# A change to a kernel

A Trainium2 kernel in raw Bass. Each change is traced through the code before it is run; then its result is given, and at the end why.

## The inputs

From the reference program:

~~~python
D_MODEL = 1024
BATCH = 1
SEQ = 256
DEPTH = 1
HEAD_DIM = 64
NSA_HEADS = 8
NSA_GROUPS = 2
NSA_REP = NSA_HEADS // NSA_GROUPS
CMP_BLOCK = 32
CMP_STRIDE = 16
CMP_HIDDEN = 256
SEL_BLOCK = 64
SEL_TOPK = 16
NSA_WINDOW = 512
NSA_QBLOCK = 128
SWA_HEADS = 8
SWA_KV_HEADS = 2
SWA_REP = SWA_HEADS // SWA_KV_HEADS
SWA_WINDOW = 128
SWA_QBLOCK = 128
D_FF = 4 * D_MODEL
NUM_BUCKETS = 32
MAX_DISTANCE = 1024
N_BIAS_HEADS = NSA_HEADS + SWA_HEADS
RMS_EPS = 1e-6
NSA_Q_DIM = NSA_HEADS * HEAD_DIM
NSA_KV_DIM = NSA_GROUPS * HEAD_DIM
SWA_Q_DIM = SWA_HEADS * HEAD_DIM
SWA_KV_DIM = SWA_KV_HEADS * HEAD_DIM
IN_SIZES = (NSA_Q_DIM,) + (NSA_KV_DIM,) * 6 + (3 * NSA_HEADS, SWA_Q_DIM, SWA_KV_DIM, SWA_KV_DIM, D_MODEL, D_MODEL)
IN_DIM = int(sum(IN_SIZES))
IN_OFFSETS = tuple(int(o) for o in np.cumsum(IN_SIZES)[:-1])
DEPTH_2 = 2
N_A_LAYERS = DEPTH_2 // 2
N_B_LAYERS = DEPTH_2 - N_A_LAYERS
POOL_WINDOWS = (2, 4, 8, 16)
N_POOL_GROUPS = len(POOL_WINDOWS)
HEAD_DIM_2 = 128
def setup_inputs(seed=0):
    out = dict(first_inputs(seed))
    for name, value in second_inputs(seed + 1).items():
        if name != "x":
            out[name + "_2"] = value
    return out
def setup_inputs(seed=0):
    import zlib
    import numpy as np
    out = dict(_drawn_inputs(seed))
    spreads = {}
    factors = {'attn_sinks': 6.858, 'kv_norm_2': 4.908, 'k_norm_2': 8.0, 'q_norm_2': 8.0}
    for name, (base, spread) in spreads.items():
        noise = np.random.default_rng([zlib.crc32(name.encode()), seed]).standard_normal(out[name].shape)
        drawn = base * np.exp(spread * noise) if base else spread * noise
        out[name] = jnp.asarray(drawn.astype(out[name].dtype))
    for name, factor in factors.items():
        out[name] = (out[name] * factor).astype(out[name].dtype)
    return out
~~~

## The kernel

This version passes the check below. Parts that the changes do not touch are left out, as marked.

~~~python
from contextlib import ExitStack
import math
import numpy as np
import concourse.bass as bass
from concourse import mybir
F32 = mybir.dt.float32
F32R = mybir.dt.float32r
ALU = mybir.AluOpType
ACT = mybir.ActivationFunctionType
AX = mybir.AxisListType
P = 128
T = 256
D = 1024
KT = D // P
# ... lines 15 to 23 left out
NMOD = 20
MLP_N = FF // 512
FFN_N = FF2 // 256
# ... lines 27 to 29 left out
START = {}
N_SLOTS = 0
for _n, _w in STAGES:
    START[_n] = N_SLOTS
# ... lines 34 to 38 left out
FFN_ORDER = [("g", 0, 0), ("g", 0, 1)]
# ... lines 40 to 42 left out
FFN_AT = {key: at for at, key in enumerate(FFN_ORDER)}
# ... lines 44 to 47 left out
MLP_AT = {key: at for at, key in enumerate(MLP_ORDER)}
# ... lines 49 to 158 left out
def build(nc, A, cst_dram, onehot_dram, dmask_dram, band_dram, bias_dram, out):
    with ExitStack() as ctx:
        def sb(name, shape, dt=F32):
            return ctx.enter_context(nc.sbuf_tensor(name, shape, dt))
        def sem(name):
            return ctx.enter_context(nc.semaphore(name))
# ... lines 165 to 176 left out
        mix = sb("mix", [P, 2048])
# ... lines 178 to 181 left out
        mods = sb("mods", [P, NMOD, KT])
        scal = sb("scal", [P, 8, KT])
# ... lines 184 to 194 left out
        bank = [ctx.enter_context(nc.psum_tensor(f"bank{i}", [P, 512], F32)) for i in range(8)]
        def const(name):
            return cst[:, CST[name][0]:CST[name][1]]
        ident, ones = const("ident"), const("ones")
        SA = {"ffn0": 0, "ffn1": 2, "kv": 3, "ffn2": 4, "moba": 5, "ffn3": 6}
        def cols(buf, a, *dims):
            n = int(np.prod(dims))
            v = buf[:, a:a + n]
            if len(dims) == 2:
                return v.rearrange("p (a b) -> p a b", a=dims[0])
            if len(dims) == 3:
                return v.rearrange("p (a b c) -> p a b c", a=dims[0], b=dims[1])
            return v
        gates = cols(wide, 0, 2, 2048)
        qn = cols(arena, 0, 4, T)
        qs = cols(arena, 1024, 4, T)
        o_swa = qs
        kT = cols(arena, 2048, 3, T)
        vv = cols(arena, 2816, 3, 2, P)
        kvr = cols(arena, 3584, 2, T)
        kvx = cols(arena, 4096, 2, 2, T)
        vcs = arena[0:16, 5120:5248].rearrange("p (g d) -> p g d", g=2)
        w2 = cols(arena, 5248, 2, 2, HD)
        cmpE = cols(acc[:, 1, :], 0, 2, 8, 16)
        blk = cols(mix, 0, 2, 480)
        bparts = [hsplit[:, 0:996], hsplit[:, 996:1992]]
        hrow = cols(mix, 1024, 2, T)[0:30]
        vrows = cols(mix, 0, 4, P)
        onehot = mix[0:32, 512:896]
        dmask = mix[0:16, 896:1280]
        relb = mix[0:32, 1280:1296]
        bvec = mix[0:16, 1600:1984]
        bias_nsa = cols(acc[:, 2, :], 0, NH, T)
        bias_swa = [cols(arena, 3584, 6, T), cols(cst, CST["cos"][0], 2, T)]
        prob1 = [mix[:, 386 * i:386 * i + 386] for i in range(4)]
        prob1T = [mix[:, 1544:1928], turned1[:]]
        prob = [mix[:, 384 * i:384 * i + 384] for i in range(3)]
        probT = [mix[:, 1152 + 384 * i:1536 + 384 * i] for i in range(2)]
        pcT = full[0:NCMP, :, :]
        mix_t = cols(mix, 0, 2, D)
        wide_t = cols(wide, 0, 2, D)
        def xs_of(e):
            return mix_t if e else wide_t
        act_g = cols(mix, 0, 2, 256)
        hf2 = cols(mix, 512, 2, 256)
        hf5 = cols(mix, 0, 2, 512)
        full2 = cols(mix, 0, KT, T)
# ... lines 242 to 247 stand in the diff
        k2 = cols(wide, 0, KT, T)
        v2 = cols(wide, 2048, 2, D)
        q2 = cols(arena, 0, KT, T)
        k_t = cols(arena, 0, 2, D)
        q_t = cols(arena, 2048, 2, D)
        q_raw, q_junk = (cols(ada[:, i, :], 0, 2, D) for i in range(2))
        turned_t = full[:].rearrange("p k n -> p (k n)").rearrange("p (t c) -> p t c", t=2)
        gain_rows = cols(turned1, 0, 2, P)
# ... lines 256 to 268 left out
        f_ready = sem("f_ready")
# ... lines 270 to 273 left out
        lo_done = sem("lo_done")
        pe_done = sem("pe_done")
# ... lines 276 to 331 left out
        o_lo = sem("o_lo")
# ... lines 333 to 335 left out
        y_hi = sem("y_hi")
        y_lo = sem("y_lo")
        g_act = sem("g_act")
        h_full = sem("h_full")
# ... lines 340 to 345 stand in the diff
        v2_taken = sem("v2_taken")
        k_taken = sem("k_taken")
        k_rotated = sem("k_rotated")
        k_turned = sem("k_turned")
# ... lines 350 to 356 left out
        dve_own = sem("dve_own")
# ... lines 358 to 365 left out
        QUERY_SLOTS = {0: (0, 0), 1: (0, 1), 3: (1304, 0), 4: (1304, 1)}
# ... lines 367 to 402 left out
        GATE_PARTS = {}
# ... lines 404 to 410 left out
        PIECE0 = {"mlp": 0, "ffn0": 2 * MLP_N, "ffn1": 2 * MLP_N + FFN_N, "ffn2": 2 * MLP_N + 2 * FFN_N,
                  "ffn3": 2 * MLP_N + 3 * FFN_N}
        PIECE_SLOT = [START["mlp"] + MLP_AT["d", i, q] for i in range(MLP_N) for q in range(2)]
# ... lines 414 to 425 left out
        def wait_f(eng, v, t, c):
            if t == 1 and c == 1:
                eng.wait_ge(pe_done, F_END[v])
            else:
                eng.wait_ge(f_ready, 3 * (v - 1) + 2 * t + c + 1)
        @block.sync
        def _(sp):
            def slot(n, view, src):
                if before(n):
                    sp.wait_ge(lo_done, before(n))
# ... lines 436 to 454 left out
            sp.dma_start(ident, cst_dram[:, 0:P]).then_inc(cst_in, 16)
            for t in range(2):
                sp.dma_start(xt[:, t, :], A["x"][0, t * P:(t + 1) * P, :]).then_inc(x_in[t], 16)
            for n in range(8):
                if n in QUERY_SLOTS:
                    c0, q = QUERY_SLOTS[n]
# ... lines 461 to 468 left out
            for n in range(8):
                c0 = q2_ + 512 * (n // 2)
                slot(G + n, v4, w_in[:, 4 * (n % 2):4 * (n % 2) + 4, c0:c0 + 512])
            pair_jobs = list(PAIR_JOBS.values())
            def up(n):
                s = UP + n
                w = A["w_up_nsa" if n % 2 else "w_up_swa"][0].rearrange("(g t d) c -> g d t c", g=2, d=HD)
                c0 = 512 * (n // 2)
                sp.wait_ge(lo_done, before(s))
                sp.dma_start(v4(raw, s)[0:HD], w[0][:, :, c0:c0 + 512]).then_inc(loaded[ring(s)], 16)
                sp.dma_start(v4(raw, s)[HD:P], w[1][:, :, c0:c0 + 512]).then_inc(loaded[ring(s)], 16)
# ... lines 480 to 501 left out
            def ffn(name):
                layer, sub = ffn_layer[name]
                wi = A["ffn_w_in_2"][layer, sub].rearrange("(k p) (a f) -> p k a f", p=P, a=2)
                wo = A["ffn_w_out_2"][layer, sub].rearrange("(k p) c -> p k c", p=P)
                for at, (kind, i, q) in enumerate(FFN_ORDER):
# ... lines 507 to 510 left out
                    sp.wait_ge(lo_done, before(n))
# ... lines 512 to 520 left out
            for n in range(8):
                c0, h = 512 * (n // 2), n % 2
# ... lines 523 to 599 left out
        def _(pe):
# ... lines 601 to 622 left out
            def piece(n):
                if n in PIECES_AT:
                    pe.wait_ge(mods_done, PIECES_AT[n])
                    partition_sum(PIECES_AT[n])
            def window(v, part):
                for r in WINDOW.get((v, part), ()):
                    if v != 4 and r and r == WINDOW.get((v, 0), WINDOW[v, part])[0]:
                        pe.wait_ge(mods_done, r)
                    partition_sum(r)
            def window_taken(v):
                pe.wait_ge(mods_done, max(WINDOW[w][-1] for w in WINDOW if w[0] == v) + 1)
            def turn_u(e, t):
                for c in range(2):
                    pe.wait_ge(u0_ready, 4 * turned(e) + 2 * t + c + 1)
                    for k in range(4):
                        ins = nc.tensor.transpose(bank[2 * t + c][:, k * P:(k + 1) * P],
                                                  xs_of(e)[:, t, 512 * c + k * P:512 * c + (k + 1) * P], ident)
                    ins.then_inc(u_turned, 1)
            def keep_busy(count, o):
# ... lines 642 to 651 stand in the diff
                    keep_busy(8, bank[3])
                if e in (5, 7):
                    keep_busy(10 if e == 5 else 14, bank[3 if e == 7 else 6])
                for t in range(2):
                    for q in range(2):
                        pe.wait_ge(lo_done, n + q + 1)
                        pe.wait_ge(u_lo, 4 * e + 2 * t + q + 1)
                        for k in range(4):
                            ins = u_part(o[t][:], n + q, 4 * q + k, k, t, q == 0 and k == 0, q == 1 and k == 3)
                        if t == 1:
                            ins.then_inc(pe_done, 1)
                        if t == 0 and q == 0:
# ... lines 664 to 674 stand in the diff
                pe.wait_ge(h_full, 2 * (chunk + 1))
                if p:
                    pe.wait_ge(h_lo, p)
                for k in range(2):
                    for t in range(2):
# ... lines 680 to 685 stand in the diff
                    s = slice(k * T + t * P, k * T + (t + 1) * P)
                    m = slice(512 * c, 512 * c + 512)
                    ins = mm3(bank[2 * t + c][:], hh[:, s], hl[:, s], v2k(whi, n)[:, k, m], v2k(wlo, n)[:, k, m],
                              first and k == 0, last and k == 1)
                return ins
            def down_wait(n, p):
                pe.wait_ge(lo_done, n + 1)
                pe.wait_ge(h_lo, p + 1)
            def down_half(n, p, t, first):
                for c in range(2):
                    ins = down_part(n, p, t, c, first, False)
                return ins
            def down(n, p, first=False):
                down_wait(n, p)
                down_half(n, p, 0, first)
                down_half(n, p, 1, first).then_inc(pe_done, 1)
                piece(n)
            def down_last(n, p):
                down_wait(n, p)
                for t in range(2):
                    for c in range(2):
                        down_part(n, p, t, c, False, True).then_inc(pe_done if t and c else f_ready, 1)
                piece(n)
            pe.wait_ge(cst_in, 16)
            keep_busy(20, bank[6])
            pe.wait_ge(mix_pre_in, 16)
            nc.tensor.transpose(bank[7][:, 384:392], vrows[0:8, 0, :], ident[0:8, 0:8]).then_inc(mix_pre_t, 1)
            keep_busy(14, bank[6])
            for c in range(2):
                for t in range(2):
                    pe.wait_ge(u0_ready, 2 * c + t + 1)
                    for k in range(4):
                        ins = nc.tensor.transpose(bank[2 + 2 * c + t][:, k * P:(k + 1) * P],
                                                  wide_t[:, t, 512 * c + k * P:512 * c + (k + 1) * P], ident)
# ... lines 720 to 722 left out
            nc.tensor.transpose(bank[7][:, 384:384 + NVEC], vrows[0:NVEC, 0, :], ident[0:NVEC, 0:NVEC]).then_inc(vec_t, 1)
            keep_busy(12, bank[6])
            def wide8(n, o, u_at=None):
                pe.wait_ge(lo_done, n + 1)
# ... lines 727 to 732 left out
                ins.then_inc(pe_done, 1)
                piece(n)
            def q_half(n, q, banks):
                pe.wait_ge(lo_done, n + 1)
# ... lines 737 to 744 left out
                ins.then_inc(pe_done, 1)
            def first_half(q, banks):
                wh, wl = v4(whi, q), v4(wlo, q)
                pe.wait_ge(u_lo, 2 * q + 2)
                for k in range(4):
                    if k == 3:
                        pe.wait_ge(lo_done, q + 1)
# ... lines 752 to 758 left out
                ins.then_inc(pe_done, 1)
            def k_and_v(n):
                pe.wait_ge(lo_done, n + 1)
# ... lines 762 to 769 left out
                ins.then_inc(pe_done, 1)
# ... lines 771 to 777 left out
            nc.tensor.transpose(bank[6][:, 288:320], vrows[0:32, 3, :], ident[0:32, 0:32]).then_inc(late_t, 1)
# ... lines 779 to 787 left out
            for a in range(2):
                pe.wait_ge(blk_lo, a + 1)
                for ii in range(16):
                    n = START["cmp"] + 2 * a + ii // 8
                    if ii % 8 == 0:
                        pe.wait_ge(lo_done, n + 1)
# ... lines 794 to 796 left out
                    if ii % 8 == 7:
                        ins.then_inc(pe_done, 1)
# ... lines 799 to 844 left out
            def gate_part(i, place):
                if (i, place) not in GATE_PARTS:
                    return
                chunk, k = GATE_PARTS[i, place]
# ... lines 849 to 854 left out
                if k % 4 == 0:
                    pe.wait_ge(lo_done, n + 1)
                for t in range(2):
                    ins = u_part(bank[(0 if chunk == 2 else 2) + t][:], n, k, k % 4, t, k == 0, k == 7)
                if k % 4 == 3:
                    ins.then_inc(pe_done, 1)
# ... lines 861 to 952 left out
            for n in range(4):
                pe.wait_ge(lo_done, UP + n + 1)
                pe.wait_ge(o_lo, 2 if n == 0 else 4)
# ... lines 956 to 962 left out
                ins.then_inc(pe_done, 1)
                if n == 2:
                    turn_y(0)
            def out_part(n, k0, t, c, o, first, last):
                for k in range(2):
                    m = slice(512 * c, 512 * c + 512)
                    ins = mm3(o[2 * t + c][:], uhi[:, k0 + k, tokens(t)], ulo[:, k0 + k, tokens(t)],
                              v2k(whi, n)[:, k, m], v2k(wlo, n)[:, k, m], first and k == 0, last and k == 1)
                return ins
            for q in range(4):
                n = START["out"] + q
                pe.wait_ge(lo_done, n + 1)
                pe.wait_ge(y_lo, q + 1)
                for t in range(2):
                    if q == 0 and t == 1:
                        pe.wait_ge(y_taken, 3)
                    for c in range(2):
                        ins = out_part(n, 2 * q, t, c, bank[0:4], q == 0, q == 3)
                        if q == 3 and not (t and c):
                            ins.then_inc(f_ready, 1)
                ins.then_inc(pe_done, 1)
                if q == 0:
                    turn_y(1)
                piece(n)
            b = START["mlp"]
            first_chunk(b, 1, [hidden_bank("mlp", 0, t) for t in range(2)])
            for i in range(1, MLP_N):
# ... lines 990 to 992 left out
                if i > 1:
                    pe.wait_ge(h_full, 2 * i)
                u_slot(b + MLP_AT["g", i, 0], 0, o)
                turn_h(2 * i - 2, i - 1, hf5, 0)
                u_slot(b + MLP_AT["g", i, 1], 1, o)
                turn_h(2 * i - 1, i - 1, hf5, 256)
                down(b + MLP_AT["d", i - 1, 0], 2 * i - 2, first=i == 1)
                if i == MLP_N - 1:
                    turn_h(2 * i, i, hf5, 0)
                down(b + MLP_AT["d", i - 1, 1], 2 * i - 1)
            i = MLP_N - 1
            turn_h(2 * i + 1, i, hf5, 256)
            down(b + MLP_AT["d", i, 0], 2 * i)
            down_last(b + MLP_AT["d", i, 1], 2 * i + 1)
            def ffn(name, e):
                b, p0, c0 = START[name], PIECE0[name], CHUNK0[name]
                o = [hidden_bank(name, 0, t) for t in range(2)]
                if e is None:
                    pe.wait_ge(k_done, 2)
                    pe.wait_ge(u2_lo, 1)
                    u_slot(b, 0, o)
                    pe.wait_ge(u2_lo, 2)
                    u_slot(b + 1, 1, o)
                else:
                    first_chunk(b, e, o)
                for i in range(1, FFN_N):
                    o = [hidden_bank(name, i, t) for t in range(2)]
                    if i > 1 or name == "ffn2":
                        pe.wait_ge(h_full, 2 * (c0 + i))
                    if i == 1 and e in (2, 4):
                        window_taken(e)
                    u_slot(b + FFN_AT["g", i, 0], 0, o)
# ... lines 1025 to 1043 stand in the diff
                for k in range(4):
                    kk = 4 * c + k
                    h = wide_t[:, t, kk * P:(kk + 1) * P]
                    ins = nc.tensor.matmul(bank[2 * t + c][:, k * P:(k + 1) * P], h,
# ... lines 1048 to 1055 left out
            def pooled(t):
                for c in range(2):
# ... lines 1058 to 1063 left out
                    ins.then_inc(pe_done if t and c else f_ready, 1)
            n = START["pool"]
            pe.wait_ge(pool_in, 32)
            keep_busy(16, bank[7])
            windows(0, 0)
            windows(0, 1)
            window(3, 0)
            pe.wait_ge(lo_done, n + 1)
# ... lines 1072 to 1075 left out
            window(3, 1)
            pooled(1)
            ffn("ffn1", 4)
# ... lines 1079 to 1088 left out
            u_slot(b + 3, 1, bank[6:8])
            pe.wait_ge(u2_full, 4)
            u_slot(b + 4, 0, bank[0:2])
# ... lines 1092 to 1094 left out
            u_slot(b + 5, 1, bank[0:2])
            u_slot(b + 6, 0, bank[2:4])
# ... lines 1097 to 1099 left out
            u_slot(b + 7, 1, bank[2:4])
            ffn("ffn2", None)
            def q_slot(n, o):
                pe.wait_ge(lo_done, n + 1)
# ... lines 1104 to 1107 left out
                ins.then_inc(pe_done, 1)
                piece(n)
# ... lines 1110 to 1123 left out
                pe.wait_ge(q_done, u // 2 + 1)
                return q2[:, u, :]
            pe.wait_ge(mods_done, len(PIECES))
            attention(8, NU, rotated, lambda u: k2[:, u, :],
# ... lines 1128 to 1143 stand in the diff
            own = [0]
            def link(ins):
                own[0] += 1
                ins.then_inc(act_own, 1)
                act.wait_ge(act_own, own[0])
            def conv(n):
                if n >= N_SLOTS:
                    return
                act.wait_ge(loaded[ring(n)], filled(n))
                if before(n):
                    act.wait_ge(pe_done, before(n))
                if n in QUERY_SLOTS:
                    for g in range(2):
                        ins = nc.scalar.activation(paired(whi, n, g), grouped(raw, n, g), ACT.Copy)
                else:
                    ins = nc.scalar.activation(whi[:, ring(n), :], raw[:, ring(n), :], ACT.Copy)
                ins.then_inc(hi_done, 1)
            def conv_tiles(n):
                act.wait_ge(loaded[ring(n)], filled(n))
                for k in range(4):
                    nc.scalar.activation(paired_tile(whi, n, k), grouped_tile(raw, n, k),
                                         ACT.Copy).then_inc(hi_done if k == 3 else tile_hi, 1)
# ... lines 1166 to 1176 left out
            def norm(v, t, parts=(0, 1)):
                for c in parts:
# ... lines 1179 to 1181 left out
                if 1 not in parts:
                    return
                link(root(t, 0))
                for c in range(2):
                    nc.scalar.activation(half_of(xs_of(v), t, c), half_of(xt, t, c), ACT.Copy,
# ... lines 1187 to 1193 left out
            def u_high(e, t):
                for c in range(2):
                    act.wait_ge(u_full, 4 * turned(e) + 2 * t + c + 1)
                    s = slice(4 * c, 4 * c + 4)
# ... lines 1198 to 1207 stand in the diff
                if silu:
                    nc.scalar.preload_act_table_set(SILU)
                u_high(v, 1)
                conv(n + 2)
# ... lines 1212 to 1220 left out
            def first_high(c):
                for t in range(2):
                    act.wait_ge(u_full, 2 * c + t + 1)
                    s = slice(4 * c, 4 * c + 4)
                    nc.scalar.activation(uhi[:, s, t * P:(t + 1) * P], full[:, s, t * P:(t + 1) * P],
                                         ACT.Copy).then_inc(u_hi, 1)
# ... lines 1227 to 1233 left out
            def entries_hi(a):
                act.wait_ge(blk_full, a + 1)
                nc.scalar.activation(bparts[a][:, 0:480], blk[:, a, :], ACT.Copy).then_inc(blk_hi, 1)
            def take_in(n):
                o = bank[n % 6]
                if n in (0, 1):
                    ins = nc.scalar.activation(qn[:, 2 * n:2 * n + 2, :], o[:], ACT.Copy, scale=HD ** -0.5)
                elif n in (3, 4):
                    ins = nc.scalar.activation(qs[:, 2 * n - 6:2 * n - 4, :], o[:], ACT.Copy, scale=HD ** -0.5)
                elif n == 2:
                    ins = nc.scalar.activation(kvr, o[:], ACT.Copy)
                else:
                    nc.scalar.activation(kT[:, n - 5, :], o[:, 0:T], ACT.Copy)
                    ins = nc.scalar.activation(vv[:, n - 5, :, :], o[:, T:2 * T], ACT.Copy)
                ins.then_inc(in_taken, 1)
            for n in range(8):
                act.wait_ge(pe_done, n + 1)
# ... lines 1251 to 1261 left out
            def take_gates(chunk):
                act.wait_ge(pe_done, G + 2 * chunk + 2)
# ... lines 1264 to 1268 left out
            for a in range(2):
                act.wait_ge(pe_done, START["cmp"] + 2 * a + 2)
# ... lines 1271 to 1274 left out
            nc.scalar.activation(h1[:].rearrange("p a m c -> p (a m) c")[:, :, 0:30],
                                 bank[6][:, 0:P].rearrange("p (a c) -> p a c", a=4)[:, :, 0:30], ACT.Copy).then_inc(h1_done, 1)
            act.wait_ge(ckv_mm, 1)
            nc.scalar.activation(kcT[:, 0:NCMP], bank[4][:, 256:256 + NCMP], ACT.Copy)
            nc.scalar.activation(vcs[0:NCMP, :, :], bank[5][0:NCMP, 256:256 + 2 * HD], ACT.Copy).then_inc(ckv_done, 1)
# ... lines 1280 to 1286 left out
            for q in range(4):
                nc.scalar.activation(pcT[:, 2 * q:2 * q + 2, :], bank[[2, 3, 6, 7][q]][0:NCMP, :],
                                     ACT.Copy).then_inc(cs_done, 1)
            def o_high(dst, src):
                nc.scalar.activation(dst, src, ACT.Copy).then_inc(o_hi, 1)
# ... lines 1292 to 1303 left out
            def first_copies(i):
                for u in (2 * i, 2 * i + 1):
# ... lines 1306 to 1308 left out
                    nc.scalar.activation(prob1T[u % 2], bank[6 + u % 2][:, 0:384], ACT.Copy).then_inc(s_copied, 1)
            for i in range(NP + 2):
# ... lines 1311 to 1320 left out
                if i == 6:
                    act.wait_ge(s_pv, NH)
                    for q in range(2):
                        nc.scalar.activation(o_swa[:, 2 * q:2 * q + 2, :], bank[2 + q][:], ACT.Copy).then_inc(o_taken, 1)
# ... lines 1325 to 1328 left out
                if i in (11, 12):
                    q = i - 11
                    act.wait_ge(o_taken, 2)
                    act.wait_ge(pe_done, G + 7)
# ... lines 1333 to 1346 left out
            def y_high(c):
                for q in (2 * c, 2 * c + 1):
                    act.wait_ge(y_turned, q + 1)
                    nc.scalar.activation(uhi[:, 2 * q:2 * q + 2, :], bank[4 + q][:], ACT.Copy).then_inc(y_hi, 1)
            act.wait_ge(pe_done, UP + 3)
# ... lines 1352 to 1354 left out
            act.wait_ge(pe_done, UP + 4)
# ... lines 1356 to 1358 left out
            conv(b + 4)
            turn(1, b + 4, normed=True)
            def h_high(p):
                act.wait_ge(h_turned, p + 1)
# ... lines 1363 to 1368 stand in the diff
                    link(nc.scalar.activation(hf5[:, t, :], hidden_bank("mlp", i, t)[:], ACT.Relu))
                    nc.scalar.activation(hf5[:, t, :], hf5[:, t, :], ACT.Square).then_inc(h_full, 1)
            b = START["mlp"]
            for at, (kind, i, q) in enumerate(MLP_ORDER[:-2]):
                if kind == "g" and i > 0:
                    h_high(2 * i - 2 + q)
                if kind == "g" and q == 1:
                    take_hidden(i)
                if kind == "d" and i == MLP_N - 2:
                    h_high(2 * MLP_N - 2 + q)
# ... lines 1379 to 1382 left out
            turn(2, b + len(MLP_ORDER), normed=True, silu=True)
            def ffn(name):
                b, p0, c0 = START[name], PIECE0[name], CHUNK0[name]
                for at, (kind, i, q) in enumerate(FFN_ORDER[:-2]):
# ... lines 1387 to 1403 stand in the diff
                root(t, 0).then_inc(pool_root, 1)
            for t in range(2):
                for c in range(2):
                    act.wait_ge(u_turned, 12 + 2 * t + c + 1)
                    nc.scalar.activation(uhi[:, 4 * c:4 * c + 4, t * P:(t + 1) * P],
                                         bank[2 * t + c][:].rearrange("p (k n) -> p k n", k=4), ACT.Copy).then_inc(u_hi, 1)
# ... lines 1410 to 1412 left out
            norm(4, 1, parts=(0,))
            u_high(4, 0)
            norm(4, 1, parts=(1,))
# ... lines 1416 to 1418 left out
            ffn("ffn1")
            b = START["kv"]
            turn(5, b)
            def k_part(c, t):
# ... lines 1423 to 1430 left out
                for h in range(4):
                    s = slice(h * P, (h + 1) * P)
                    ins = nc.scalar.activation(dst[:, s], src[:, s], ACT.Copy, scale=k_root_of[:, t, 4 * c + h:4 * c + h + 1])
                ins.then_inc(k_taken, 1)
            def heads_copy(p, dst, src, turned, done):
                act.wait_ge(turned, p + 1)
                nc.scalar.activation(dst[:, 2 * p:2 * p + 2, :], src[:], ACT.Copy).then_inc(done, 1)
            def q_roots(h0, count, parts):
                for t, src in parts:
                    nc.scalar.activation(q_raw[:, t, h0 * P:(h0 + count) * P], src, ACT.Copy).then_inc(q_taken, 1)
# ... lines 1441 to 1449 left out
                nc.scalar.activation(q, q, ACT.Copy, scale=-P ** -0.5).then_inc(q_root, 1)
            def take_v(c):
                for t in range(2):
                    nc.scalar.activation(v2[:, t, 512 * c:512 * c + 512], bank[2 * c + t][:], ACT.Copy).then_inc(v2_taken, 1)
            def u2_high(c):
                s = slice(4 * c, 4 * c + 4)
                nc.scalar.activation(uhi[:, s, :], full2[:, s, :], ACT.Copy).then_inc(u2_hi, 1)
            conv(b + 3)
            act.wait_ge(pe_done, b + 2)
# ... lines 1459 to 1462 left out
            act.wait_ge(pe_done, b + 4)
# ... lines 1464 to 1469 left out
            act.wait_ge(pe_done, b + 6)
            take_v(0)
            conv(b + 8)
            act.wait_ge(pe_done, b + 7)
# ... lines 1474 to 1486 left out
            act.wait_ge(pe_done, b + 2)
# ... lines 1488 to 1492 left out
            act.wait_ge(pe_done, b + 3)
# ... lines 1494 to 1497 left out
            def attention(count, base, between):
                for u in range(count + 2):
# ... lines 1500 to 1509 left out
                    if 0 <= v < count:
# ... lines 1511 to 1514 left out
                        nc.scalar.activation(probT[w % 2], bank[6 + w % 2][:, 0:384], ACT.Copy).then_inc(s_copied, 1)
# ... lines 1516 to 1533 left out
        def _(dve):
# ... lines 1535 to 1551 left out
            def conv(n):
                if n >= N_SLOTS:
                    return
                dve.wait_ge(hi_done, n + 1)
                if n in QUERY_SLOTS:
                    for g in range(2):
                        ins = nc.vector.tensor_tensor(paired(wlo, n, g), grouped(raw, n, g),
                                                      paired(whi, n, g).bitcast(F32), ALU.subtract)
                else:
                    ins = nc.vector.tensor_tensor(wlo[:, ring(n), :], raw[:, ring(n), :],
                                                  whi[:, ring(n), :].bitcast(F32), ALU.subtract)
                ins.then_inc(lo_done, 1)
                for j in JOBS_AT.get(n, ()):
                    job(j)
# ... lines 1566 to 1572 left out
            def take_sums(pieces):
# ... lines 1574 to 1585 left out
                for r in pieces:
# ... lines 1587 to 1591 left out
                    if m in GAIN_OF:
                        name, g = GAIN_OF[m]
                        link(nc.vector.scalar_tensor_tensor(out=scal[:, SA[name], :], in0=mods[:, m, :], scalar=1.0,
# ... lines 1595 to 1598 left out
            def take_window(v, parts=(0, 1)):
                take_sums([r for part in parts for r in WINDOW.get((v, part), ())])
            def add_x(v, t, c):
                s = slice(512 * c, 512 * c + 512)
                w = F_WEIGHT[v] if v in F_WEIGHT else st[:, t, 7:8]
                wait_f(dve, v, t, c)
                link(nc.vector.scalar_tensor_tensor(out=mix_t[:, t, s], in0=f_bank(v, t, c)[:], scalar=w,
                                                    in1=crow[F_ROW[v]][:, s], op0=ALU.mult, op1=ALU.mult))
                nc.vector.tensor_tensor(xt[:, t, s], xt[:, t, s], mix_t[:, t, s], ALU.add).then_inc(x_ready, 1)
            def affine(dst, t, c, g, shift, done):
                if shift is None:
# ... lines 1610 to 1614 left out
                for k in range(4):
                    kk = 4 * c + k
                    ins = nc.vector.tensor_scalar(dst[:, kk, t * P:(t + 1) * P], bank[2 * t + c][:, k * P:(k + 1) * P],
                                                  g[:, kk:kk + 1], shift[:, kk:kk + 1], ALU.mult, ALU.add)
                ins.then_inc(done, 1)
            def make_full(e, t, g, shift):
# ... lines 1621 to 1628 stand in the diff
                                            uhi[:, s, t * P:(t + 1) * P].bitcast(F32), ALU.subtract).then_inc(u_lo, 1)
            def add_all(v):
                for t in range(2):
                    if v not in F_WEIGHT:
# ... lines 1633 to 1648 stand in the diff
            dve.wait_ge(mix_pre_t, 1)
            nc.vector.tensor_copy(vec[:, 0:8], bank[7][:, 384:392]).then_inc(mix_pre_done, 1)
            dve.wait_ge(mix_pre_done, 1)
            dve.wait_ge(root0, 1)
# ... lines 1653 to 1664 left out
            def first_low(c):
                for t in range(2):
                    dve.wait_ge(u_hi, 2 * c + t + 1)
                    s = slice(4 * c, 4 * c + 4)
                    nc.vector.tensor_tensor(ulo[:, s, t * P:(t + 1) * P], full[:, s, t * P:(t + 1) * P],
                                            uhi[:, s, t * P:(t + 1) * P].bitcast(F32), ALU.subtract).then_inc(u_lo, 1)
            def conv_tile(n, k):
# ... lines 1672 to 1675 left out
                nc.vector.tensor_tensor(paired_tile(wlo, n, k), grouped_tile(raw, n, k), paired_tile(whi, n, k).bitcast(F32),
                                        ALU.subtract).then_inc(lo_done if k == 3 else tile_lo, 1)
# ... lines 1678 to 1708 left out
            def entries_lo(a):
                dve.wait_ge(blk_hi, a + 1)
                nc.vector.tensor_tensor(bparts[a][:, 480:960], blk[:, a, :], bparts[a][:, 0:480].bitcast(F32), ALU.subtract).then_inc(blk_lo, 1)
# ... lines 1712 to 1731 left out
            nc.vector.tensor_tensor(E, E, over_blocks(S[0]), ALU.subtract).then_inc(cs_dve, 1)
# ... lines 1733 to 1743 left out
            def o_low(q, o):
                s = slice(2 * q, 2 * q + 2)
                nc.vector.tensor_tensor(ulo[:, s, :], o, uhi[:, s, :].bitcast(F32), ALU.subtract).then_inc(o_lo, 1)
# ... lines 1747 to 1798 left out
            def gated(n, c0, banks):
                dve.wait_ge(pe_done, UP + n + 1)
# ... lines 1801 to 1808 left out
            def y_low(c):
                for q in (2 * c, 2 * c + 1):
                    dve.wait_ge(y_hi, q + 1)
                    s = slice(2 * q, 2 * q + 2)
                    nc.vector.tensor_tensor(ulo[:, s, :], bank[4 + q][:].rearrange("p (a b) -> p a b", a=2),
                                            uhi[:, s, :].bitcast(F32), ALU.subtract).then_inc(y_lo, 1)
# ... lines 1815 to 1836 left out
            turn(1, b, vec[:, vrow("mlp_pre")], None)
            take_window(1)
            conv(b + 2)
            def h_low(p):
                dve.wait_ge(h_hi, p + 1)
                nc.vector.tensor_tensor(hb(p)[1], bank[6][:], hb(p)[0].bitcast(F32), ALU.subtract).then_inc(h_lo, 1)
            for at, (kind, i, q) in enumerate(MLP_ORDER[:-2]):
                if kind == "g" and i > 0:
                    h_low(2 * i - 2 + q)
                if kind == "d" and i == MLP_N - 2:
                    h_low(2 * MLP_N - 2 + q)
                conv(b + at + 3)
                take_piece(b + at)
            b = START["ffn0"]
            dve.wait_ge(row_in["mlp_post"], 16)
            turn(2, b, scal[:, SA["ffn0"], :], mods[:, 0, :])
            take_window(2)
# ... lines 1854 to 1858 left out
            def ffn(name):
                b, p0, c0 = START[name], PIECE0[name], CHUNK0[name]
                g0 = 2 * (c0 - MLP_N)
                for at, (kind, i, q) in enumerate(FFN_ORDER[:-2]):
                    if (kind, q) == ("g", 0) and i > 0:
                        h_low(p0 + i - 1)
                    if (kind, q) == ("g", 1):
                        for t in range(2):
                            dve.wait_ge(g_act, g0 + 2 * i + t + 1)
# ... lines 1868 to 1874 stand in the diff
                        gains_on_angles(0 if name == "ffn1" else 1)
                    if name == "ffn0" and at == 6:
                        dve.wait_ge(row_in["pool_scale"], 16)
                        nc.vector.tensor_tensor(crow[1], crow[1], crow[2], ALU.mult).then_inc(c5_scaled, 1)
                        dve.wait_ge(c5_scaled, 1)
            ffn("ffn0")
            n = START["pool"]
            def pool_input(t):
                dve.wait_ge(pool_root, t + 1)
                for c in range(2):
                    s = slice(512 * c, 512 * c + 512)
                    link(nc.vector.scalar_tensor_tensor(out=wide_t[:, t, s], in0=xt[:, t, s], scalar=st[:, t, 3:4],
                                                        in1=crow[4][:, s], op0=ALU.mult, op1=ALU.mult))
                    nc.vector.tensor_tensor(wide_t[:, t, s], wide_t[:, t, s], crow[3][:, s], ALU.add).then_inc(pool_h, 1)
            def pool_low(t):
                for c in range(2):
                    dve.wait_ge(u_hi, 12 + 2 * t + c + 1)
                    s = slice(4 * c, 4 * c + 4)
                    nc.vector.tensor_tensor(ulo[:, s, t * P:(t + 1) * P], bank[2 * t + c][:].rearrange("p (k n) -> p k n", k=4),
                                            uhi[:, s, t * P:(t + 1) * P].bitcast(F32), ALU.subtract).then_inc(u_lo, 1)
            def add_half(v, t):
# ... lines 1896 to 1903 stand in the diff
            add_half(4, 0)
            pool_low(1)
            add_half(4, 1)
            make_full(4, 0, scal[:, SA["ffn1"], :], mods[:, 6, :])
            u_low(4, 0)
            conv(n + 2)
            make_full(4, 1, scal[:, SA["ffn1"], :], mods[:, 6, :])
            u_low(4, 1)
            take_window(3)
            take_window(4)
# ... lines 1914 to 1920 stand in the diff
                    affine(full2, t, c, scal[:, SA["ffn2"], :], mods[:, 9, :], u2_full)
            conv(b + 2)
            def rotate(dst, src, turned, cos, sin):
# ... lines 1924 to 1944 left out
            def u2_low(c):
                dve.wait_ge(u2_hi, c + 1)
                s = slice(4 * c, 4 * c + 4)
                nc.vector.tensor_tensor(ulo[:, s, :], full2[:, s, :], uhi[:, s, :].bitcast(F32),
                                        ALU.subtract).then_inc(u2_lo, 1)
# ... lines 1950 to 1959 left out
            u2_low(0)
            conv(b + 9)
            conv(b + 10)
# ... lines 1963 to 1969 stand in the diff
            for t in range(2):
                dve.wait_ge(q_taken, t + 1)
                rotate_four(t, 0, q_t, q_raw[:, t, 0:512]).then_inc(q_rotated, 1)
# ... lines 1973 to 2017 left out
            conv(b + 7)
            conv(b + 8)
            b = START["ffn3"]
# ... lines 2021 to 2027 stand in the diff
    nc = bacc.Bacc("TRN2", target_bir_lowering=False, num_devices=1)
    tables = dict(zip(("table_cst", "table_onehot", "table_mask", "table_band"), shape_constants()))
    arrays, aps = {}, {}
# ... lines 2031 to 2043 left out
~~~

## The check

Each version is built for the chip and then run in the instruction-level simulator with its race detector on. The run must end, and the outputs must be finite and agree with the reference within bounds. A version can fail by a data race, a semaphore race, a deadlock, NaN or inf, wrong values, a read of memory that it has not written, or a refusal by the build. The simulator fills memory that was never written with NaN and refuses most reads of bytes that still belong to an earlier tile.

## Change 1, to the kernel above

~~~diff
--- before.py
+++ after.py
@@ -242,6 +242,9 @@
         crow = [acc[:, 2, 0:D], acc[:, 2, D:2 * D], arena[:, 4480:5504]]
         def hb(p):
             return hsplit[:, (p % 2) * 1024:(p % 2) * 1024 + 512], hsplit[:, (p % 2) * 1024 + 512:(p % 2) * 1024 + 1024]
+        def token_half(a, t):
+            return a.rearrange("p (k n) -> p k n", k=2)[:, :, t * P:(t + 1) * P]
+        FFNS = ("ffn0", "ffn1", "ffn2", "ffn3")
         crow += [arena[:, 0:D], arena[:, D:2 * D]]
         band = cols(arena, 2048, 4, 272)
         pool_g = arena[:, 3136:3136 + D]
@@ -340,6 +343,10 @@
         h_turned = sem("h_turned")
         h_hi = sem("h_hi")
         h_lo = sem("h_lo")
+        last_mm = sem("last_mm")
+        last_turned = sem("last_turned")
+        last_hi = sem("last_hi")
+        last_lo = sem("last_lo")
         pool_in = sem("pool_in")
         pool_root = sem("pool_root")
         pool_h = sem("pool_h")
@@ -642,10 +649,14 @@
                 for _ in range(count):
                     nc.tensor.transpose(o[:, 0:P], ident, ident)
             def first_chunk(n, e, o):
-                window(e, 0)
-                if e == 2:
-                    keep_busy(18, bank[5])
-                turn_u(e, 0)
+                if e in (5, 7):
+                    turn_u(e, 0)
+                    window(e, 0)
+                else:
+                    window(e, 0)
+                    if e == 2:
+                        keep_busy(18, bank[5])
+                    turn_u(e, 0)
                 window(e, 1)
                 if e == 4:
                     pe.wait_ge(x_ready, 16)
@@ -664,11 +675,13 @@
                             turn_u(e, 1)
                 piece(n)
                 piece(n + 1)
-            def u_slot(n, q, o):
+            def u_slot(n, q, o, last=False):
                 pe.wait_ge(lo_done, n + 1)
                 for t in range(2):
                     for k in range(4):
                         ins = u_part(o[t][:], n, 4 * q + k, k, t, q == 0 and k == 0, q == 1 and k == 3)
+                    if last and t == 0:
+                        ins.then_inc(last_mm, 1)
                 ins.then_inc(pe_done, 1)
                 piece(n)
             def turn_h(p, chunk, hf, c0):
@@ -680,6 +693,15 @@
                         ins = nc.tensor.transpose(bank[6][:, k * T + t * P:k * T + (t + 1) * P],
                                                   hf[:, t, c0 + k * P:c0 + (k + 1) * P], ident)
                 ins.then_inc(h_turned, 1)
+            def turn_last(name, p, chunk, t):
+                pe.wait_ge(h_full, 2 * chunk + t + 1)
+                pe.wait_ge(h_lo, p)
+                if t:
+                    pe.wait_ge(last_lo, FFNS.index(name) + 1)
+                for k in range(2):
+                    ins = nc.tensor.transpose(bank[6][:, k * T + t * P:k * T + (t + 1) * P],
+                                              hf2[:, t, k * P:(k + 1) * P], ident)
+                ins.then_inc(h_turned if t else last_turned, 1)
             def down_part(n, p, t, c, first, last):
                 hh, hl = hb(p)
                 for k in range(2):
@@ -1025,19 +1047,26 @@
                     if i == 1 and name == "ffn2":
                         pe.wait_ge(k_done, 4)
                     turn_h(p0 + i - 1, c0 + i - 1, hf2, 0)
-                    u_slot(b + FFN_AT["g", i, 1], 1, o)
+                    u_slot(b + FFN_AT["g", i, 1], 1, o, last=i == FFN_N - 1)
                     n = b + FFN_AT["d", i - 1, 0]
                     if i == 1 and name == "ffn2":
                         pe.wait_ge(v2_taken, 4)
                     if i < FFN_N - 1:
                         down(n, p0 + i - 1, first=i == 1)
                 i = FFN_N - 1
-                down_wait(n, p0 + i - 1)
-                down_half(n, p0 + i - 1, 0, False)
-                turn_h(p0 + i, c0 + i, hf2, 0)
-                down_half(n, p0 + i - 1, 1, False).then_inc(pe_done, 1)
-                piece(n)
-                down_last(b + FFN_AT["d", i, 0], p0 + i)
+                last, p = b + FFN_AT["d", i, 0], p0 + i
+                turn_last(name, p, c0 + i, 0)
+                down_wait(n, p - 1)
+                down_half(n, p - 1, 0, False)
+                pe.wait_ge(lo_done, last + 1)
+                pe.wait_ge(last_lo, FFNS.index(name) + 1)
+                for c in range(2):
+                    down_part(last, p, 0, c, False, True).then_inc(f_ready, 1)
+                turn_last(name, p, c0 + i, 1)
+                down_half(n, p - 1, 1, False).then_inc(pe_done, 1)
+                pe.wait_ge(h_lo, p + 1)
+                for c in range(2):
+                    down_part(last, p, 1, c, False, True).then_inc(pe_done if c else f_ready, 1)
             ffn("ffn0", 2)
             def windows(t, c):
                 pe.wait_ge(pool_h, 2 * t + c + 1)
@@ -1128,16 +1157,17 @@
                       lambda u, kt: v2[:, kt, u * P:(u + 1) * P],
                       lambda u: bank[u // 2][:, (u % 2) * T:(u % 2 + 1) * T],
                       lambda u: None, lambda u: True, lambda u: True, last_heads)
-            for q in range(4):
-                n = START["wo"] + q
-                pe.wait_ge(lo_done, n + 1)
-                pe.wait_ge(o_lo, 4 + q + 1)
-                for t in range(2):
-                    for c in range(2):
-                        ins = out_part(n, 2 * q, t, c, bank[4:8], q == 0, q == 3)
-                        if q == 3 and not (t and c):
-                            ins.then_inc(f_ready, 1)
-                ins.then_inc(pe_done, 1)
+            n = START["wo"]
+            for q, t in ((0, 0), (0, 1), (1, 0), (1, 1), (2, 0), (3, 0), (2, 1), (3, 1)):
+                if t == 0:
+                    pe.wait_ge(lo_done, n + q + 1)
+                    pe.wait_ge(o_lo, 4 + q + 1)
+                for c in range(2):
+                    ins = out_part(n + q, 2 * q, t, c, bank[4:8], q == 0, q == 3)
+                    if q == 3 and not (t and c):
+                        ins.then_inc(f_ready, 1)
+                if t:
+                    ins.then_inc(pe_done, 1)
             ffn("ffn3", 7)
         @block.scalar
         def _(act):
@@ -1198,10 +1228,12 @@
                     nc.scalar.activation(uhi[:, s, t * P:(t + 1) * P], full[:, s, t * P:(t + 1) * P],
                                          ACT.Copy).then_inc(u_hi, 1)
             def turn(v, n, normed=False, silu=False):
-                conv(n + 1)
                 if normed:
+                    conv(n + 1)
                     post(v)
                 norm(v, 0)
+                if not normed:
+                    conv(n + 1)
                 norm(v, 1, parts=(0,))
                 u_high(v, 0)
                 norm(v, 1, parts=(1,))
@@ -1363,6 +1395,15 @@
                 if p >= 2:
                     act.wait_ge(pe_done, PIECE_SLOT[p - 2] + 1)
                 nc.scalar.activation(hb(p)[0], bank[6][:], ACT.Copy).then_inc(h_hi, 1)
+            def last_high(name, t):
+                p = PIECE0[name] + FFN_N - 1
+                if t:
+                    act.wait_ge(h_turned, p + 1)
+                else:
+                    act.wait_ge(last_turned, FFNS.index(name) + 1)
+                    act.wait_ge(pe_done, PIECE_SLOT[p - 2] + 1)
+                nc.scalar.activation(token_half(hb(p)[0], t), token_half(bank[6][:], t),
+                                     ACT.Copy).then_inc(h_hi if t else last_hi, 1)
             def take_hidden(i):
                 act.wait_ge(pe_done, START["mlp"] + MLP_AT["g", i, 1] + 1)
                 for t in range(2):
@@ -1387,17 +1428,23 @@
                     if (kind, q) == ("g", 0) and i > 0:
                         h_high(p0 + i - 1)
                     if (kind, q) == ("g", 1):
-                        act.wait_ge(pe_done, b + at + 1)
                         for t in range(2):
+                            if t == 0 and i == FFN_N - 1:
+                                act.wait_ge(last_mm, FFNS.index(name) + 1)
+                            else:
+                                act.wait_ge(pe_done, b + at + 1)
                             nc.scalar.activation(act_g[:, t, :], hidden_bank(name, i, t)[:, 0:256],
                                                  ACT.Silu).then_inc(g_act, 1)
+                        if i == FFN_N - 1:
+                            last_high(name, 0)
                     conv(b + at + 3)
-                h_high(p0 + FFN_N - 1)
+                last_high(name, 1)
                 nc.scalar.preload_act_table_set(LN_EXP)
             ffn("ffn0")
             n = START["pool"]
-            conv(n + 1)
             for t in range(2):
+                if t:
+                    conv(n + 1)
                 for c in range(2):
                     act.wait_ge(x_ready, 8 + 2 * t + c + 1)
                     link(square(half_of(xt, t, c), half_of(mix_t, t, c), t, c))
@@ -1621,8 +1668,8 @@
                 for c in range(2):
                     dve.wait_ge(u_turned, 4 * e + 2 * t + c + 1)
                     affine(full, t, c, g, shift, u_full)
-            def u_low(e, t):
-                for c in range(2):
+            def u_low(e, t, parts=(0, 1)):
+                for c in parts:
                     dve.wait_ge(u_hi, 4 * e + 2 * t + c + 1)
                     s = slice(4 * c, 4 * c + 4)
                     nc.vector.tensor_tensor(ulo[:, s, t * P:(t + 1) * P], full[:, s, t * P:(t + 1) * P],
@@ -1633,16 +1680,34 @@
                         dve.wait_ge(f_root, 2 * (v - 1) + t + 1)
                     for c in range(2):
                         add_x(v, t, c)
-            def turn(v, n, g, shift):
+            def last_low(name, t):
+                p = PIECE0[name] + FFN_N - 1
+                if t:
+                    dve.wait_ge(h_hi, p + 1)
+                else:
+                    dve.wait_ge(last_hi, FFNS.index(name) + 1)
+                nc.vector.tensor_tensor(token_half(hb(p)[1], t), token_half(bank[6][:], t), token_half(hb(p)[0], t).bitcast(F32),
+                                        ALU.subtract).then_inc(h_lo if t else last_lo, 1)
+            def turn(v, n, g, shift, ending=None):
                 if v not in F_WEIGHT:
                     conv(n + 1)
-                add_all(v)
-                if v == 6:
-                    take_window(6, parts=(0,))
-                make_full(v, 0, g, shift)
-                u_low(v, 0)
                 if v in F_WEIGHT:
+                    add_x(v, 0, 0)
+                    add_x(v, 0, 1)
+                    if ending:
+                        last_low(ending, 1)
+                    add_x(v, 1, 0)
+                    if v == 6:
+                        take_window(6, parts=(0,))
+                    make_full(v, 0, g, shift)
+                    u_low(v, 0, parts=(0,))
+                    add_x(v, 1, 1)
+                    u_low(v, 0, parts=(1,))
                     conv(n + 1)
+                else:
+                    add_all(v)
+                    make_full(v, 0, g, shift)
+                    u_low(v, 0)
                 make_full(v, 1, g, shift)
                 u_low(v, 1)
             nc.vector.memset(eps[:], EPS).then_inc(eps_ready, 1)
@@ -1868,7 +1933,7 @@
                             nc.vector.tensor_tensor(hf2[:, t, :], act_g[:, t, :], hidden_bank(name, i, t)[:, 256:512],
                                                     ALU.mult).then_inc(h_full, 1)
                         if i == FFN_N - 1:
-                            h_low(p0 + i)
+                            last_low(name, 0)
                     conv(b + at + 3)
                     take_piece(b + at)
                     if (name, at) in (("ffn1", 8), ("ffn2", 12)):
@@ -1896,8 +1961,9 @@
                 for c in range(2):
                     add_x(v, t, c)
             add_half(3, 0)
+            last_low("ffn0", 1)
+            pool_input(0)
             conv(n + 1)
-            pool_input(0)
             add_half(3, 1)
             pool_low(0)
             pool_input(1)
@@ -1914,7 +1980,7 @@
             conv(n + 3)
             ffn("ffn1")
             b = START["kv"]
-            turn(5, b, scal[:, SA["kv"], :], mods[:, 18, :])
+            turn(5, b, scal[:, SA["kv"], :], mods[:, 18, :], "ffn1")
             take_window(5)
             for t in range(2):
                 for c in range(2):
@@ -1963,7 +2029,7 @@
             u2_low(1)
             ffn("ffn2")
             b = START["wq"]
-            turn(6, b, scal[:, SA["moba"], :], mods[:, 12, :])
+            turn(6, b, scal[:, SA["moba"], :], mods[:, 12, :], "ffn2")
             take_window(6, parts=(1,))
             conv(b + 2)
             conv(b + 3)
@@ -2021,7 +2087,11 @@
             turn(7, b, scal[:, SA["ffn3"], :], mods[:, 15, :])
             conv(b + 2)
             ffn("ffn3")
-            add_all(8)
+            for t in range(2):
+                add_x(8, t, 0)
+                add_x(8, t, 1)
+                if t == 0:
+                    last_low("ffn3", 1)
 def kernel(**inputs):
     import concourse.bacc as bacc
     from concourse.bass_utils import run_bass_kernel_spmd
~~~

### Trace

1. Hunks in order.
   - `token_half` and `FFNS` are added.
   - Semaphores `last_mm`, `last_turned`, `last_hi`, `last_lo` are added.
   - `first_chunk`: for e in (5,7), `turn_u(e, 0)` (banks 0, 1) now precedes `window(e, 0)`.
   - `u_slot`: optional `last_mm` increment after the t=0 matmuls.
   - `turn_last`: a per-token-half transpose of `hf2` into bank 6.
   - PE `ffn` tail: the two halves of the last piece are interleaved with the last two down slots. Two `piece` calls go.
   - `wo`: (q, t) order changed, banks 4 to 7.
   - ACT `turn`: `conv(n + 1)` moves for unnormed turns.
   - ACT `last_high`, the `last_mm` wait and the pool `conv` move.
   - DVE `u_low` parts, `last_low`, reordered `turn`, `add_half`/`pool_input`/`conv` order, `ending` arguments, and the loop for v=8.

2. `token_half` views 512 columns as [P, 2, 256] and takes t*128 to t*128+127. `turn_last` writes `k * T + t * P`, which are the same columns for k=0, 1. The shapes agree at [P, 2, 128] in `last_high` and `last_low`. ACT and DVE may both read PSUM, and DVE takes one PSUM input here, the other being `hsplit` in SBUF.

3. Can bank 6 collide between engines? PE transposes t=0 and increments `last_turned`. ACT waits on it, copies and increments `last_hi`. DVE waits on that, subtracts and increments `last_lo`. PE waits for `last_lo` before the t=1 transposes. Then `h_turned`, `h_hi` and `h_lo` order the second half. Between them PE writes only banks 0 and 1. The Trainium skill's rule of one engine per bank and quadrant holds here.

4. `last_mm`: for ffn0 ACT waits for 1, for ffn3 for 4, with one increment per ffn at i = FFN_N-1. The t=0 bank is complete then, while PE still fills the t=1 bank. DVE reads columns 256:512 of the t=0 bank only after `g_act`, so ACT and DVE are serialized. Rewriting `act_g` is behind ACT's own earlier `h_high(p0 + i - 1)`, whose `h_turned` followed `h_full`, hence DVE's last read.

5. Deadlock in the tail? PE needs `lo_done` of `last`. Assuming the order ends with g(L,1), d(L-1), d(L), the conversion of slot `last` is issued at g(L,0) by `conv(b + at + 3)`, ahead of the new copies. `last_high(name, 0)` needs `PIECE_SLOT[p - 2]`, a down slot finished in iteration L-1. For t=1, DVE does `add_x(v, 0, 0)` and `add_x(v, 0, 1)`, whose `f_ready` values come before PE's wait for `h_lo >= p + 1`, then `last_low`. No cycle appears. The order lists themselves are left out.

6. Counts: three `f_ready` increments in the order (0,0), (0,1), (1,0), then `pe_done` on (1,1), as `wait_f` expects. `down_half(n, p - 1, 1)` gives the previous slot's `pe_done` first. The chains in banks 0 to 3 still end with `last=True`. The removed `piece` calls concern the last two slots. DVE's `take_piece` runs only over `FFN_ORDER[:-2]`, so no partner is visible there; `PIECES_AT` is left out.

7. What else now overlaps, since `f_ready` for t=0 is raised before the t=1 half is transposed? The PE queue is:
   - `down_part(last, p, 0, c, False, True).then_inc(f_ready, 1)` for c=0, 1;
   - `turn_last(name, p, c0 + i, 1)`, which reads `hf2[:, 1, k * P:(k + 1) * P]`.

   `hf2 = cols(mix, 512, 2, 256)`, so t=0 is `mix` columns 512:768 and t=1 is 768:1024.

8. Who writes `mix` after `f_ready`? `add_x` writes `mix_t[:, t, s]`, with `mix_t = cols(mix, 0, 2, D)`. For t=0, c=0 that is `mix` 0:512, the bytes of `act_g`. DVE itself read these before, and ACT wrote them before `g_act`. For t=0, c=1 it is `mix` 512:1024, which covers `hf2[:, 1, :]` at 768:1024.

9. Is that write ordered after the PE read? After ffn0, `add_half(3, 0)` runs c=0, then c=1, and only then `last_low("ffn0", 1)`. The c=1 wait is `f_ready >= 3*2 + 0 + 1 + 1 = 8`. PE raises the 8th increment on the last matmul of `down_part(last, p, 0, 1, ...)`, which precedes the four-operand-half transposes of `turn_last(..., 1)`: two instructions, k=0 and k=1. Their completion is first signalled by `h_turned`. DVE learns of that through ACT's `h_hi`, first waited on in `last_low(..., 1)`, after the write.

10. Could another wait close it? `turn_last(1)` waits on `h_full`, `h_lo` and `last_lo`, all incremented by DVE before `add_x`, so they order earlier DVE work before PE and not PE's read before the later write. `link` waits on DVE's own semaphore. `wait_f` shows nothing further for (0,1). In program order PE's next signal after the eighth `f_ready` is `h_turned`. The transposes are thus unordered with the `scalar_tensor_tensor` output in columns 768:1024. Before the change `turn_h` read both halves ahead of any `f_ready` of this v, so the same wait covered them.

11. The pattern repeats at `turn(5, ..., "ffn1")`, `turn(6, ..., "ffn2")` and the v=8 loop: both t=0 `add_x` calls stand before `last_low`. In time PE probably reads first, since the two transposes are short, so the values would most likely come out right. The engines are still independent, and nothing but timing protects those bytes.

12. Remaining places, briefly. `wo`: for q=2, 3 the t=0 parts run first; `pe_done` stays in slot order and `f_ready` order is (0,0), (0,1), (1,0). `first_chunk` for 5 and 7: banks 0 and 1 are rewritten after `u0_ready`; for e=5 this follows DVE's reads through `x_ready`, and for e=7 the result sits in banks 4 to 7. In `turn`, `u_low` parts keep the waits `4 * e + 2 * t + c + 1`. In ACT `turn` the moved `conv` still precedes the slot's use, and DVE's `conv(n + 1)` comes later than it. `take_window(6, parts=(0,))` uses banks in left-out lines.

13. Weighing: no build refusal, deadlock or count error shows. The one fault is the unordered pair in steps 7 to 10: PE reading `hf2[:, 1, :]` against DVE writing `mix_t[:, 0, 512:1024]`, first met at the end of ffn0. The missing order is present on every schedule, so the race detector is expected to report it there. Wrong values would need an unlucky delay of PE and rank below.

Verdict before the run: it fails with a data race (chance of passing: 12 in 100).

### Result

The version failed with a data race.

~~~text
RaceCondition: Single-core race (core 0)
WRITE(mix) without proper synchronization with prior op READ(mix) which is PE instruction #2989, but this WRITE is only synchronized with PE instructions through #2988.
Prior Instruction I-4140 :  PE Matmult wait:S[last_lo]>=1 out=[dt.float32@bank6_set+128:[[512, 128], [1, 128]]] in=[dt.float32@cst_set:[[1056, 128], [1, 128]], dt.float32@mix_set+768:[[2048, 128], [1, 128]]] start_tensor_calc=True stop_tensor_calc=True is_transpose=True tile_size=(128, 128) tile_position=(0, 0) 
Current Instruction I-10529 : DVE TensorScalarPtr wait:S[f_ready]>=8 out=[dt.float32@mix_set+512:[[2048, 128], [1, 512]]] in=[dt.float32@bank1_set:[[512, 128], [1, 512]], 0.5, dt.float32@acc_set+4608:[[6144, 128], [1, 512]]] op0=AluOpType.mult reverse0=False op1=AluOpType.mult reverse1=False apply_transpose=False is_tensor_scalar_addr=False is_scalar_tensor_tensor=True is_tensor_tensor_scan=False negate_second_output=False  update:S[dve_own]++1
~~~

## Trying a fix

Steps 9 to 11 found this: DVE I-10529 writes mix 512:1024 after `f_ready` 8, covering only PE #2988, while PE #2989 (I-4140) reads mix from 768. The write needs `h_turned`; a wait in `add_x` also serves v = 5, 6 and 8.

~~~diff
--- before.py
+++ after.py
@@ -1650,4 +1650,7 @@
                 w = F_WEIGHT[v] if v in F_WEIGHT else st[:, t, 7:8]
                 wait_f(dve, v, t, c)
+                ending_at = {3: "ffn0", 5: "ffn1", 6: "ffn2", 8: "ffn3"}
+                if v in ending_at and t == 0 and c == 1:
+                    dve.wait_ge(h_turned, PIECE0[ending_at[v]] + FFN_N)
                 link(nc.vector.scalar_tensor_tensor(out=mix_t[:, t, s], in0=f_bank(v, t, c)[:], scalar=w,
                                                     in1=crow[F_ROW[v]][:, s], op0=ALU.mult, op1=ALU.mult))
~~~

The count `PIECE0 + FFN_N` equals the `p + 1` that `last_high` awaits, raised by the last transpose of `hf2[:, 1, :]`. PE reaches it needing only `h_full`, `h_lo` and `last_lo`, all raised by DVE earlier, so no cycle arises. The same wait guards all four endings. What remains is a second fault hidden behind the first, likely in the reordered turns or in the left-out windows and pieces; it weighs less than the closed race. Chance of passing: 80 in 100.

The patched version passed the check.

The run confirms that waiting for `h_turned` before `add_x(v, 0, 1)` removes the race; the patched version was not run on a chip. The patch cures the fault and gives up only the overlap of that add with the second half's two transposes, keeping the split tails and the other reorderings. The three later endings get the same wait; no run tested any of the four alone, and the printed lines show no further place.

## Why change 1 failed

The deciding rule is that a semaphore vouches only for what its engine had finished, or had waited for, up to the increment, so a write over scratch that another engine reads must wait for a signal raised after the last read of it. It comes from the code and the message, and from the Trainium skill's architecture page: engines run independently. Before the change `turn_h` read both token halves ahead of these increments, so the wait for the result also covered the scratch.

On a chip the waits of the second `turn_last` are already met when `f_ready` rises, so PE likely reads first; whether it ever loses is not run.

The trace in hindsight. The forecast before the run was right, and steps 7 to 10 decided it. Step 5 rested on an assumed end of `FFN_ORDER`, and steps 6 and 12 met left-out lines (`PIECES_AT`, window banks). The patched version keeps these parts and passed, so the simulator met no deadlock or count fault there. Step 11's "PE probably reads first" is a guess that no run on a chip shows. Its repeats at ffn1, ffn2 and ffn3 have the same order in the code, but the message names only ffn0.

To carry over. When a result's semaphore is raised earlier by splitting a tail into halves, list every read the same engine still issues after that increment, and compare its columns with the scratch that the waiting engine overwrites, aliases of one buffer included.
